# A change to a kernel

A Trainium2 kernel in raw Bass. Each change is traced through the code before it is run; then its result is given, and at the end why.

## The inputs

From the reference program:

~~~python
D_MODEL = 1024
BATCH = 1
SEQ = 512
DEPTH = 2
MLA_HEADS = 8
MLA_Q_LORA = 256
MLA_KV_LORA = 128
MLA_NOPE = 64
MLA_ROPE = 32
MLA_V = 64
SWA_HEADS = 8
SWA_KV_HEADS = 2
SWA_HEAD_DIM = 64
SWA_WINDOW = 128
SB_HEADS = 8
SB_HEAD_DIM = 64
D_FF = 4 * D_MODEL
BLOCK = 128
ROPE_THETA = 10000.0
EPS = 1e-6
N_BRANCHES = 3
MIX_A = MLA_HEADS * MLA_V
MIX_B = SWA_HEADS * SWA_HEAD_DIM
MIX_C = SB_HEADS * SB_HEAD_DIM
SPLIT_SIZES = (
    MLA_Q_LORA, MLA_KV_LORA, MLA_ROPE,
    SWA_HEADS * SWA_HEAD_DIM, SWA_KV_HEADS * SWA_HEAD_DIM, SWA_KV_HEADS * SWA_HEAD_DIM,
    SB_HEADS * SB_HEAD_DIM, SB_HEADS * SB_HEAD_DIM, SB_HEADS * SB_HEAD_DIM,
    N_BRANCHES * D_MODEL,
)
IN_WIDTH = sum(SPLIT_SIZES)
SPLIT_POINTS = [int(v) for v in np.cumsum(SPLIT_SIZES)[:-1]]
kernel_name = "hybrid_mla_swa_sinks_stickbreak_gated"
_drawn_inputs = setup_inputs
def setup_inputs(seed: int = 0) -> dict:
    key = jax.random.key(seed)
    ks = jax.random.split(key, 24)
    f32 = jnp.float32
    def dense(k, fan_in, fan_out):
        return jax.random.normal(k, (DEPTH, fan_in, fan_out), f32) * fan_in ** -0.5
    def gain(k, n):
        return 1.0 + 0.05 * jax.random.normal(k, (DEPTH, n), f32)
    x = jax.random.normal(ks[0], (BATCH, SEQ, D_MODEL), f32)
    start = jax.random.randint(ks[1], (BATCH, 1), 0, 1024, dtype=jnp.int32)
    positions = start + jnp.arange(SEQ, dtype=jnp.int32)[None, :]
    return {
        "x": x,
        "positions": positions,
        "g_mix_pre": gain(ks[2], D_MODEL),
        "w_in": dense(ks[3], D_MODEL, IN_WIDTH),
        "b_gate": 0.02 * jax.random.normal(ks[4], (DEPTH, N_BRANCHES * D_MODEL), f32),
        "g_q_lat": gain(ks[5], MLA_Q_LORA),
        "g_kv_lat": gain(ks[6], MLA_KV_LORA),
        "w_uq": dense(ks[7], MLA_Q_LORA, MLA_HEADS * (MLA_NOPE + MLA_ROPE)),
        "w_ukv": dense(ks[8], MLA_KV_LORA, MLA_HEADS * (MLA_NOPE + MLA_V)),
        "swa_sinks": 0.5 * jax.random.normal(ks[9], (DEPTH, SWA_HEADS), f32),
        "w_o_mla": dense(ks[10], MIX_A, D_MODEL),
        "w_o_swa": dense(ks[11], MIX_B, D_MODEL),
        "w_o_sb": dense(ks[12], MIX_C, D_MODEL),
        "w_out": dense(ks[13], D_MODEL, D_MODEL),
        "g_mix_post": gain(ks[14], D_MODEL),
        "g_mlp_pre": gain(ks[15], D_MODEL),
        "w_up": dense(ks[16], D_MODEL, D_FF),
        "w_down": dense(ks[17], D_FF, D_MODEL),
        "g_mlp_post": gain(ks[18], D_MODEL),
    }
def setup_inputs(seed=0):
    import zlib
    import numpy as np
    out = dict(_drawn_inputs(seed))
    spreads = {}
    factors = {'b_gate': 7.508, 'g_q_lat': 5.988, 'g_kv_lat': 3.084, 'swa_sinks': 7.632}
    for name, (base, spread) in spreads.items():
        noise = np.random.default_rng([zlib.crc32(name.encode()), seed]).standard_normal(out[name].shape)
        drawn = base * np.exp(spread * noise) if base else spread * noise
        out[name] = __import__('jax').numpy.asarray(drawn.astype(out[name].dtype))
    for name, factor in factors.items():
        out[name] = (out[name] * factor).astype(out[name].dtype)
    return out
~~~

## The kernel

This version passes the check below. Parts that the changes do not touch are left out, as marked.

~~~python
from contextlib import ExitStack
import concourse.bass as bass
import numpy as np
from concourse import mybir
ALU = mybir.AluOpType
ACT = mybir.ActivationFunctionType
F32 = mybir.dt.float32
F32R = mybir.dt.float32r
I32 = mybir.dt.int32
P = 128
DEPTH, D, SEQ = 2, 1024, 512
HEADS, HEAD = 8, 64
ROPE_DIM, Q_LORA, KV_LORA = 32, 256, 128
# ... lines 14 to 95 left out
IDENT, SWAP, NEG_TRI, NEG_ONE, ONE, MASK_CAUSAL, MASK_PREV, MASK_STRICT, NEG_PART, TRI01 = range(10)
# ... lines 97 to 111 left out
CAUSAL_COLS, BANDED_COLS = 1280, 896
# ... lines 113 to 121 left out
        self.sem, self.per, self.now = sem, per, now
    def __call__(self, n):
        return self.sem, self.per * self.now[0] + n
def trunk(nc, A_x, A_pos, A_w, A_vec, A_const, A_trig, A_first, out):
    x_spill = nc.dram_tensor("x_spill", (P, KT, SEQ), F32).ap()
    now = [0]
    with ExitStack() as ctx:
        at = [nc.sbuf_base + (-nc.sbuf_base) % 32]
        def place(name, shape, dt, offset=None):
            size = int(np.prod(shape[1:])) * 4
            if offset is None:
                offset = at[0]
                at[0] += size + (-size) % 32
            return nc.alloc_sbuf_tensor_at(name, shape, dt, offset=offset)
# ... lines 136 to 143 left out
        cst = place("cst", [P, 9, P], F32R)
# ... lines 145 to 150 left out
        def vec(i, rows=slice(0, P), layer=None):
# ... lines 152 to 156 left out
        r1 = at[0]
        at[0] += 49152
        o_hi = [place("o_hi0", [P, PAIRS, SEQ], F32R, r1)]
        o_lo = [place("o_lo0", [P, PAIRS, SEQ], F32R, r1 + 8192)]
        side_raw = place("side_raw", [P, 2, CH], F32, r1 + 8192)
        side_lo = place("side_lo", [P, 2, CH], F32R, r1 + 8192)
        side_hi = place("side_hi", [P, 2, CH], F32R, r1 + 24576)
        mix = place("mix", [P, KT, SEQ], F32, r1 + 32768)
        u_hi = [place("u_hi0", [P, KT, SEQ], F32R, r1)]
        u_lo = [place("u_lo0", [P, KT, SEQ], F32R, r1 + 16384)]
        y = place("y", [P, KT, SEQ], F32, r1 + 32768)
# ... lines 168 to 179 left out
        mv_hi = place("mv_hi", [P, NB, PAIRS, 3, HEAD], F32R, r2 + 28672)
        mv_lo = place("mv_lo", [P, NB, PAIRS, 3, HEAD], F32R, r2 + 28672 + 12288)
# ... lines 182 to 204 left out
        rs02, rst2, rstd2 = (place(n, [P, 2, SEQ], F32, r1 + 4096 * i)
                             for i, n in enumerate(("rs02", "rst2", "rstd2")))
        cst_f = place("cst_f", [P, N_CONST], F32, r1)
        pos_i = place("pos_i", [P, SEQ], I32, r1 + 16384 + 14336)
# ... lines 209 to 219 left out
        bmx = [place("bmx0", [P, SEQ], F32R, r1 + 16384 + 14336), place("bmx1", [P, SEQ], F32R, r3 + 10752)]
# ... lines 221 to 227 left out
        rstd = place("rstd", [P, SEQ], F32, r3 + 12288)
        rsq = place("rsq", [P, SEQ], F32, r3 + 14336)
        hf = place("hf", [P, 3, SEQ], F32, r3 + 16384)
        gate = place("gate", [P, 2, SEQ], F32, r3 + 20480)
        relu = place("relu", [P, 2, SEQ], F32, r2 + 32768)
        usq = place("usq", [P, 2, SEQ], F32, r3 + 18432)
# ... lines 234 to 241 stand in the diff
        mqf = place("mqf", [P, SEQ], F32, r1 + 16384 + 14336)
        bank = [ctx.enter_context(nc.psum_tensor(f"bank{i}", [P, SEQ], F32)) for i in range(8)]
        proj, score = bank[0:2], bank[2:5]
        pv_bank, rot_bank, norm_bank = bank[6], bank[7], bank[7]
        side_bank = bank[3]
        band = [[bank[2], bank[3]], [bank[4], bank[5]]]
        stick = [[(bank[2], 0), (bank[3], 0), (bank[4], 0)], [(bank[5], 0), (bank[7], 0), (bank[4], 256)]]
        STICK_COLS = (512, 512, 256)
# ... lines 250 to 262 left out
        def signal(name, per):
            return Signal(sem(name), per, now)
        whi = signal("w_hi_ready", CHUNKS)
        wlo = signal("w_lo_ready", CHUNKS)
        full = signal("tile_full", TILES)
# ... lines 268 to 293 left out
        mq_h = signal("mla_q_hi", 8)
        mq_l = signal("mla_q_lo", 8)
        mk_h = signal("mla_k_hi", 8)
        mk_l = signal("mla_k_lo", 4)
        mv_h = signal("mla_v_hi", 4)
        mv_l = signal("mla_v_lo", 4)
# ... lines 300 to 308 stand in the diff
        rpo_l = signal("rope_out_lo", 5)
        wv_h = signal("swa_v_hi", 1)
        wv_ones = signal("swa_v_ones", 2)
        sbh = signal("sb_in_hi", 12)
        sbl = signal("sb_in_lo", 8)
        score_full = signal("score_full", 60)
# ... lines 315 to 374 left out
        def tile_bank(name):
            return (proj + [side_bank, bank[4]])[slot(name)[0]]
        def k_bank(h):
            return tile_bank(("mla_k", h)) if h else bank[4]
        def k_freed(h):
            return freed(("mla_k", h)) if h else mk_free(1)
        def v_bank(j):
            return (bank[5], bank[7], pv_bank, tile_bank(("mla_v", NB - 1)))[j]
# ... lines 383 to 385 left out
        def free_of(name):
            return freed(name)[0]
# ... lines 388 to 410 left out
        with nc.Block() as block:
# ... lines 412 to 444 left out
            def _(pe):
# ... lines 446 to 473 left out
                def take_bank(name):
                    if slot(name)[1]:
                        pe.wait_ge(free_of(name), slot(name)[1])
# ... lines 477 to 482 left out
                def tile(name, hi, lo, ready=None, halfway=None, cols=ALL):
# ... lines 484 to 486 left out
                    for t in range(KT):
# ... lines 488 to 491 left out
                        mm = three(tile_bank(name)[:, cols], [(weight(c, t), (hi[:, t, cols], lo[:, t, cols]))],
# ... lines 493 to 498 left out
                def three_halves(names, ready, j):
                    def piece(name, t, h):
                        cols = HALVES[h]
                        return three(tile_bank(name)[:, cols],
# ... lines 503 to 519 left out
                def three_tiles(names):
                    for t in range(KT):
# ... lines 522 to 524 left out
                        for name in names:
                            mm = three(tile_bank(name)[:, :], [(weight(C[name], t), (h_hi[:, t, :], h_lo[:, t, :]))],
# ... lines 527 to 529 left out
                def turn(name, of_name, src):
                    pe.wait_ge(*freed(of_name))
                    take_bank(name)
                    for j in range(NB):
                        tok = slice(j * P, (j + 1) * P)
                        mm = pe.matmul(tile_bank(name)[:, tok], src[:, tok], cst[:, IDENT, :].bitcast(F32), start=j == 0,
                                       stop=True, skip_group_check=True)
                    mm.then_inc(full.sem, 1)
                def out_tile(b, t):
# ... lines 539 to 541 left out
                    three(tile_bank(name)[:, :], [(weight(c, 4 * (t % 2) + q), (o_hi[b % 2][:, q, :], o_lo[b % 2][:, q, :]))
                                                  for q in range(PAIRS)]).then_inc(full.sem, 1)
                def causal_mask(to, off, b, mask):
                    if b == 1:
                        return add(to[:, off:off + SEQ].rearrange("p (j q) -> p j q", q=P)[:, 0:NB:NB - 1, :],
                                   cst[:, IDENT, :], cst[:, mask:mask + 1, :].broadcast_to([P, 2, P]))
                    return add(to[:, off:off + P], cst[:, IDENT, :], cst[:, mask, :])
# ... lines 549 to 554 left out
                def less_biggest(n, pieces, banks, biggest_):
                    pe.wait_ge(*mx_all(n + 1))
                    for i, (j, q0, w, b, col) in enumerate(pieces):
                        mm = add(banks[b][:, col:col + w], cst[:, NEG_PART, :], biggest_[:, q0:q0 + w])
# ... lines 559 to 566 left out
                def values(n, pieces, vals):
# ... lines 568 to 570 left out
                    for i, (j, q0, w, b, col) in enumerate(pieces):
                        if pieces is BANDED:
                            s = slice(q0 * 2, q0 * 2 + w)
                            probs = bp_hi[:, s], bp_lo[:, s]
                        else:
                            s = slice(b * SEQ + col, b * SEQ + col + w)
# ... lines 577 to 579 left out
                def mla_q(h):
# ... lines 581 to 584 left out
                    three(tile_bank(("mla_q", h))[:, :], [(weight(c, t), (cqn_hi[:, t, :], cqn_lo[:, t, :]))
# ... lines 586 to 593 left out
                def mla_v(j):
                    c, name = C["mla_v",], ("mla_v", j)
                    s, tok = chunk_at(c), slice(j * P, (j + 1) * P)
# ... lines 597 to 609 left out
                    scores(CAUSAL, [(b, 0) for b in score],
                           lambda j: (mk_hi[:, s, j * P:(j + 1) * P], mk_lo[:, s, j * P:(j + 1) * P]),
                           lambda q0, w: (mq_hi[:, s, q0:q0 + w], mq_lo[:, s, q0:q0 + w]))
                def mla_values(h):
                    if h == 0:
                        pe.wait_ge(*mv_l(NB))
# ... lines 616 to 628 stand in the diff
                    for n, (j, q0, w, b, col) in enumerate(BANDED):
                        for i in range(3):
                            for r in range(2):
                                rows = slice(HEAD * r, HEAD * (r + 1))
                                pe.matmul(band[r][b][:, col:col + w], (wk_lo if i == 2 else wk_hi)[rows, j * P:(j + 1) * P],
                                          (wq_lo if i == 1 else wq_hi)[rows, t, q0:q0 + w], start=col == 0 and i == 0,
                                          stop=i == 2, skip_group_check=True)
                        if n % 2:
                            both = cst[:, MASK_CAUSAL:MASK_PREV + 1, :].rearrange("p a c -> p (a c)")
                            for r in range(2):
                                if b == 0:
                                    mm = add(band[r][0][:, :].rearrange("p (a c) -> p a c", a=2), cst[:, IDENT, :],
                                             both.unsqueeze(1).broadcast_to([P, 2, 2 * P]))
                                else:
                                    add(band[r][1][:, 0:2 * P], cst[:, IDENT, :], both)
                                    mm = add(band[r][1][:, 2 * P:3 * P], cst[:, IDENT, :], cst[:, MASK_CAUSAL, :])
                            mm.then_inc(score_full.sem, 2)
                def stick_scores(p):
# ... lines 647 to 651 left out
                    def piece(n, rows_of):
                        j, q0, w, b, col = CAUSAL[n]
                        key, query = slice(j * P, (j + 1) * P), slice(q0, q0 + w)
                        for i in range(3):
                            for r in rows_of:
                                rows = slice(HEAD * r, HEAD * (r + 1))
# ... lines 658 to 669 left out
                def stick_tail(h):
                    pe.wait_ge(*sp_l(h + 1))
                    for n, (j, q0, w, b, col) in enumerate(CAUSAL):
# ... lines 673 to 675 left out
                        for (j2, q2, w2, b2, col2) in CAUSAL:
# ... lines 677 to 680 left out
                            s = slice(b2 * SEQ + col2, b2 * SEQ + col2 + w2)
                            add(o, cst[:, m, :], sp_hi[:, s])
                            add(o, cst[:, m, :], sp_lo[:, s])
                        if n != 1:
                            causal_mask(to, off, b, MASK_STRICT).then_inc(tail_full.sem, 1)
                def stick_values(h):
# ... lines 687 to 690 left out
                    for i, (j, q0, w, b, col) in enumerate(CAUSAL):
                        s = slice(b * SEQ + col, b * SEQ + col + w)
# ... lines 693 to 711 left out
                pe.matmul(bank[2][:, :], cst[:, ONE, :], cst[:, 0:4, :], start=True, stop=True,
                          skip_group_check=True).then_inc(warmed, 1)
                for now[0] in range(DEPTH):
# ... lines 715 to 732 left out
                    for h in range(HEADS):
# ... lines 734 to 738 left out
                            tile(("swa_q", 0), h_hi, h_lo)
                        mla_values(h)
                        between = (lambda: mla_shift(h + 1)) if h + 1 < HEADS else None
                        if h + 3 < HEADS:
                            tile(("gate", 0, h + 3), h_hi, h_lo, None, between)
                        elif h == HEADS - 3:
# ... lines 745 to 756 stand in the diff
                    pe.wait_ge(*o_l(PAIRS))
                    for t in range(PAIRS):
                        n = 2 * t
                        if t:
                            band_values(n - 1)
                        out_tile(0, n)
# ... lines 763 to 770 stand in the diff
                        if t + 1 < PAIRS:
                            band_scores(t + 1)
                    stick_scores(0)
                    band_values(HEADS - 1)
                    tile(("stick_vt", 0), h_hi, h_lo)
                    for p in range(PAIRS):
# ... lines 777 to 825 left out
            def _(act):
                LN_EXP = "natural_log_exp_and_others"
                def split(c):
# ... lines 829 to 833 left out
                    act.activation(chunk_in(gc, w_hi, side_hi)[:, 0:w], chunk_in(gc, raw, side_raw)[:, 0:w], ACT.Copy)\
                       .then_inc(whi.sem, 1)
                def table_sin(n, to, i, rows):
                    act.wait_ge(angle_set, n)
                    act.activation(to[rows, :], tab[rows, i, :], ACT.Sin, scale=trig[rows, 4 * i + 3:4 * i + 4])\
# ... lines 839 to 849 left out
                def guess(n, to, src, bias, scale, square=None):
                    act.activation(to, src, ACT.Ln, bias=bias, scale=scale).then_inc(rs_guess.sem, 1)
                    act.wait_ge(*rs_guess(n + 1))
                    act.activation(to, to, ACT.Exp, scale=-0.5).then_inc(rs_guess.sem, 1)
# ... lines 854 to 860 left out
                def tile_ready(name):
                    act.wait_ge(*full(T[name] + 1))
                def next_in(t, gain, cols=ALL):
                    act.activation(h_hi[:, t, cols], x[:, t, cols], ACT.Copy, scale=gain)\
# ... lines 865 to 867 left out
                def soft_out(n):
                    to, rows = dn[0:HEAD, :], slice(HEAD, P)
                    if n < HEADS:
                        if n % 2:
                            to, rows = dn[HEAD:P, :], slice(0, HEAD)
# ... lines 873 to 881 left out
                    act.activation(to, to, ACT.Exp, scale=-1.0).then_inc(den_inv.sem, 1)
                def band_hi(n):
                    soft_hi(HEADS + n, bs_f[n % 2][:, :], bp_hi[:, :])
                def sink_exp(n):
# ... lines 886 to 888 left out
                    act.activation(dn[HEAD:P, :], bmxr[n % 2][HEAD:P, :].bitcast(F32), ACT.Exp, scale=-1.0,
                                   bias=vec(V_SINK + head, slice(HEAD, P))).then_inc(sink_e.sem, 1)
                def out_hi(n):
                    b, q = n // 2 // PAIRS, n // 2 % PAIRS
                    act.wait_ge(*pv_free(n + 1))
                    act.activation(o_hi[b][:, q, :], of[:, :], ACT.Copy).then_inc(o_h.sem, 1)
                def soft_exp(n):
                    if n < HEADS:
                        to, banks, widths, scale = s_f, score, STICK_COLS, float((HEAD + ROPE_DIM) ** -0.5)
                    else:
                        to, banks, widths, scale = bs_f[n % 2], band[n % 2], (SEQ, BANDED_COLS - SEQ), 1.0
                    if n:
                        act.wait_ge(*p_l(n if n <= HEADS else n - 1))
                    for b, w in enumerate(widths):
                        act.wait_ge(*shift(banks_of(n) + b + 1))
                        act.activation(to[:, b * SEQ:b * SEQ + w], banks[b][:, 0:w], ACT.Exp, scale=scale)\
                           .then_inc(p_exp.sem, 1)
                def soft_hi(n, src, dst):
# ... lines 907 to 909 left out
                    act.activation(dst, src, ACT.Copy).then_inc(p_h.sem, 1)
                def mla_q(h):
                    act.wait_ge(*mq_f(h + 1))
                    act.activation(mq_hi[:, h % 2, :], mqf[:, :], ACT.Copy).then_inc(mq_h.sem, 1)
                    if h % 2 == 0:
                        tile_ready(("mla_k", h))
                        for s in range(2):
                            act.activation(mk_hi[0:HEAD, s, :], k_bank(h)[HEAD * s:HEAD * (s + 1), :],
                                           ACT.Copy).then_inc(mk_h.sem, 1)
                    split(C["mla", h] + 2)
                def mla_v(j):
                    tile_ready(("mla_v", j))
                    act.activation(mv_hi[:, j, :, 0:3:2, :],
                                   v_bank(j)[:, :].rearrange("p (q r d) -> p q r d", q=PAIRS, r=2), ACT.Copy)\
                       .then_inc(mv_h.sem, 1)
# ... lines 925 to 932 stand in the diff
                def stick_in(p, i):
                    name = ("stick", p, i)
                    if i < 2:
                        if p:
                            split(C[name] + 2)
                        act.wait_ge(*freed(name))
                        src = tmp[:, :]
                    else:
                        tile_ready(name)
                        act.activation(sb_v[p % 2][:, :, :, 0:HEAD],
                                       tile_bank(name)[:, :].rearrange("p (j r d) -> p j r d", j=NB, r=2), ACT.Copy)\
                           .then_inc(sbh.sem, 1)
                        return
                    act.activation(stick_in_hi(p, i), src, ACT.Copy).then_inc(sbh.sem, 1)
# ... lines 947 to 954 left out
                def stick_hi(h):
# ... lines 956 to 958 left out
                    act.activation(sp_hi[:, :], fb[h % 2][:, :], ACT.Copy).then_inc(sp_h.sem, 1)
# ... lines 960 to 966 left out
                def stick_probs_hi(h):
                    act.wait_ge(*a_exp(3 * h + 3))
                    act.wait_ge(*pv_full(2 * HEADS + h))
                    act.activation(p_hi[:, :], fb[h % 2][:, :], ACT.Copy).then_inc(p_h.sem, 1)
                def stick_part(h):
# ... lines 972 to 974 left out
                    act.activation(ra[HEAD * (h % 2):HEAD * (h % 2 + 1), :], pv_bank[0:HEAD, :], ACT.Copy)                       .then_inc(sbo_part.sem, 1)
                def stick_out(p):
                    act.wait_ge(*sbo(2 * p + 2))
                    act.activation(o_hi[0][:, p, :], ra[:, :], ACT.Copy).then_inc(sbo_h.sem, 1)
                def gate_soft(t):
                    to = mix[:, t, :]
                    act.wait_ge(*freed(("gate", 0, t)))
                    act.activation(to, to, ACT.Exp, scale=-1.0, bias=less_b(t)).then_inc(gate_step.sem, 1)
# ... lines 983 to 985 left out
                    act.activation(to, to, ACT.Exp, scale=-1.0).then_inc(mix_gate.sem, 1)
# ... lines 987 to 989 left out
                def mix_high(t):
                    act.wait_ge(*mix_add(KT + t + 1))
                    act.activation(mix_hi[:, t, :], mix[:, t, :], ACT.Copy).then_inc(mix_h.sem, 1)
                def up(g):
                    for t in range(KT):
# ... lines 995 to 999 left out
                        if g < GROUPS - 1:
                            tile_ready(name)
# ... lines 1002 to 1004 left out
                            act.activation(relu[:, n % 2, :], tile_bank(name)[:, :], ACT.Relu).then_inc(free_of(name), 1)
# ... lines 1006 to 1012 left out
                def out_part(t, h):
                    name = ("out", t, h) if t >= HALF else ("out", t)
                    cols = cols_of(t, h)
                    tile_ready(name)
                    square(POST, t, tile_bank(name), h)
                    act.activation(y[:, t, cols], tile_bank(name)[:, cols], ACT.Copy, scale=vec(V_POST + t))\
                       .then_inc(free_of(name), 1)
                def down_part(t, h):
# ... lines 1021 to 1023 left out
                    act.activation(y[:, t, cols], y[:, t, cols], ACT.Copy, scale=vec(V_MPOST + t))
                def first_high(i):
                    act.wait_ge(first_loaded[i], 16)
                    act.activation(first(w_hi, i), first(raw, i), ACT.Copy).then_inc(first_hi, 1)
# ... lines 1028 to 1046 left out
                act.sem_inc(whi.sem, 3)
                x_square(KT - 1)
                split(3)
                table_sin(1, tab[:, 3, :], 3, slice(HEAD, P))
                act.wait_ge(const_loaded, 16)
                act.wait_ge(warmed, 1)
                act.activation(cst[:, :, :], cst_f[:, 0:9 * P].rearrange("p (a c) -> p a c", a=9), ACT.Copy)\
                   .then_inc(const_set, 1)
                act.activation(tri01[:, :], cst_f[:, TRI01 * P:(TRI01 + 1) * P], ACT.Copy).then_inc(const_set, 1)
# ... lines 1056 to 1058 left out
                for now[0] in range(DEPTH):
                    for i in range(3):
                        tile_ready(("latent", i))
                        act.activation(cf[:, i, :], tile_bank(("latent", i))[:, :], ACT.Copy)\
                           .then_inc(free_of(("latent", i)), 1)
# ... lines 1064 to 1076 left out
                    for i, to in enumerate((cqn_hi[:, 0, :], cqn_hi[:, 1, :], ckn_hi[:, :])):
                        act.wait_ge(*hf_set(i + 1))
                        act.activation(to, hf[:, i, :], ACT.Copy).then_inc(lat_h.sem, 1)
                    act.wait_ge(*kr_sum(1))
                    for s in range(2):
                        act.activation(mk_hi[HEAD:P, s, :], ra[HEAD:P, :], ACT.Copy).then_inc(kr_hi.sem, 1)
                    mla_q(0)
                    act.wait_ge(*kr_lo(1))
                    act.activation(mk_lo[HEAD:P, 1, :], mk_lo[HEAD:P, 0, :], ACT.Copy).then_inc(kr_lo.sem, 1)
# ... lines 1086 to 1125 left out
                    act.activation(wv_hi[:, :, :, 0:HEAD],
                                   tile_bank(("swa_v",))[:, :].rearrange("p (j v d) -> p j v d", j=NB, v=2),
                                   ACT.Copy).then_inc(wv_h.sem, 1)
# ... lines 1129 to 1287 left out
            def _(dve):
# ... lines 1289 to 1305 left out
                def angle(i):
                    step(dve.tensor_scalar(tab[:, i, :], ang, PI_BELOW, -PI_BELOW, ALU.min, ALU.max))
                    dve.sem_inc(angle_set, 1)
                def angle_ahead(i):
# ... lines 1310 to 1315 left out
                    dve.sem_inc(angle_set, 1)
                def split(c):
# ... lines 1318 to 1322 left out
                    dve.tensor_tensor(chunk_in(gc, w_lo, side_lo)[:, 0:w], chunk_in(gc, raw, side_raw)[:, 0:w],
                                      chunk_in(gc, w_hi, side_hi)[:, 0:w].bitcast(F32), ALU.subtract).then_inc(wlo.sem, 1)
# ... lines 1325 to 1337 left out
                def newton(n, total, count, start, t, to):
                    dve.scalar_tensor_tensor(out=t, in0=t, scalar=-0.5 / count, in1=total,
                                             op0=ALU.mult, op1=ALU.mult).then_inc(rs_step.sem, 1)
                    dve.wait_ge(*rs_step(2 * n + 1))
                    dve.scalar_tensor_tensor(out=to, in0=t, scalar=1.5, in1=start,
                                             op0=ALU.add, op1=ALU.mult).then_inc(rs_step.sem, 1)
                    dve.wait_ge(*rs_step(2 * n + 2))
                def norm_refine(j, h=0):
                    n, cols = SUM_OF[j, h], ALL if j == MPRE else HALVES[h]
                    dve.wait_ge(*rs_guess(2 * n + 2))
                    dve.tensor_tensor(rst[:, cols], rs0[:, cols], rs0[:, cols], ALU.mult).then_inc(rs_square.sem, 1)
                    dve.wait_ge(*rs_square(n + 1))
                    newton(n, sum_bank(h)[:, cols], D, rs0[:, cols], rst[:, cols], rstd[:, cols])
                def next_lo(t, n, gain, cols=ALL):
                    dve.wait_ge(*hhi(n))
                    dve.scalar_tensor_tensor(out=h_lo[:, t, cols], in0=x[:, t, cols], scalar=gain,
                                             in1=h_hi[:, t, cols].bitcast(F32), op0=ALU.mult,
                                             op1=ALU.subtract).then_inc(hlo.sem, 2 if cols is ALL else 1)
                def residual(p, h, n0, then):
                    cols, n1, pairs = HALVES[h], n0 + KT // 2 * h, KT // 2
                    def scaled_pair(q):
# ... lines 1359 to 1361 left out
                        dve.tensor_tensor(hf[:, 0:2, HALVES[q % 2]], y[:, 2 * q:2 * q + 2, cols], both, ALU.mult)\
# ... lines 1363 to 1383 left out
                def tile_ready(name):
                    dve.wait_ge(*full(T[name] + 1))
                def scaled(name, to, scale=1.0):
                    tile_ready(name)
                    if scale == 1.0:
                        ins = dve.tensor_tensor(to, tile_bank(name)[:, :], rstd_x[:, :], ALU.mult)
                    else:
                        ins = dve.scalar_tensor_tensor(out=to, in0=tile_bank(name)[:, :], scalar=scale, in1=rstd_x[:, :],
                                                       op0=ALU.mult, op1=ALU.mult)
                    ins.then_inc(free_of(name), 1)
                def probs_lo(n, src, hi, lo):
                    dve.wait_ge(*p_h(n + 1))
                    dve.tensor_tensor(lo, src, hi.bitcast(F32), ALU.subtract).then_inc(p_l.sem, 1)
# ... lines 1397 to 1417 left out
                def soft_out(n):
                    dve.wait_ge(*den_inv(2 * n + 2))
                    rows = slice(HEAD * (n % 2), HEAD * (n % 2 + 1))
                    if n > 1:
                        dve.wait_ge(*o_l(n // 2))
                    own = rows if n < HEADS else slice(0, HEAD)
                    dve.tensor_tensor(of[rows, :], pv_bank[own, :], dn[own, :], ALU.mult)\
                       .then_inc(pv_free.sem, 1)
                def out_lo(n):
# ... lines 1427 to 1429 left out
                    dve.tensor_tensor(o_lo[b][:, q, :], of[:, :], o_hi[b][:, q, :].bitcast(F32), ALU.subtract)\
                       .then_inc(o_l.sem, 1)
                def mla_q(h):
                    name = ("mla_q", h)
                    tile_ready(name)
                    if h:
                        dve.wait_ge(*mq_l(h))
                    dve.tensor_tensor(mqf[:, :], tile_bank(name)[:, :], QPE, ALU.mult).then_inc(mq_f.sem, 1)
                    dve.wait_ge(*mq_f(h + 1))
                    dve.sem_inc(free_of(name), 1)
                def mla_qk(h):
                    dve.wait_ge(*mq_h(h + 1))
                    dve.tensor_tensor(mq_lo[:, h % 2, :], mqf[:, :], mq_hi[:, h % 2, :].bitcast(F32), ALU.subtract)\
                       .then_inc(mq_l.sem, 1)
                    if h % 2 == 0:
                        keys = k_bank(h)
                        dve.wait_ge(*mk_h(h + 1))
                        dve.tensor_tensor(mk_lo[0:HEAD, 0, :], keys[0:HEAD, :], mk_hi[0:HEAD, 0, :].bitcast(F32),
                                          ALU.subtract).then_inc(mk_l.sem, 1)
                        dve.wait_ge(*mk_h(h + 2))
                        dve.tensor_tensor(mk_lo[0:HEAD, 1, :], keys[HEAD:P, :], mk_hi[0:HEAD, 1, :].bitcast(F32),
                                          ALU.subtract).then_inc(k_freed(h)[0], 1)
                    split(C["mla", h] + 2)
                def mla_v(j):
                    dve.wait_ge(*mv_h((j + 1) % NB + 1))
                    ins = dve.tensor_tensor(mv_lo[:, j, :, 0:3:2, :],
                                            v_bank(j)[:, :].rearrange("p (q r d) -> p q r d", q=PAIRS, r=2),
                                            mv_hi[:, j, :, 0:3:2, :].bitcast(F32), ALU.subtract)
                    ins.then_inc(mv_l.sem, 1)
                    if j == NB - 1:
                        dve.wait_ge(*mv_l(1))
                        dve.sem_inc(free_of(("mla_v", j)), 1)
# ... lines 1462 to 1486 stand in the diff
                    dve.wait_ge(*rpo_h(n + 1))
                    dve.tensor_tensor(dst, ra[:, :], hi.bitcast(F32), ALU.subtract).then_inc(rpo_l.sem, 1)
                def band_biggest(n):
                    biggest(HEADS + n, [BANDED[0], BANDED[2], BANDED[1], BANDED[3]], band[n % 2],
                            bmx[n % 2], vec(V_SINK + n // 2 + 4 * (n % 2)))
                def band_den(n):
                    dve.wait_ge(*pv_full(HEADS + n + 1))
                    dve.wait_ge(*sink_e(n + 1))
                    dve.tensor_tensor(dn[HEAD:P, :], pv_bank[HEAD:P, :], dn[HEAD:P, :], ALU.add).then_inc(den.sem, 1)
                def band_lo(n):
                    probs_lo(HEADS + n, bs_f[n % 2][:, :], bp_hi[:, :], bp_lo[:, :])
                def mixed(t):
                    name = ("o", 0, t)
                    tile_ready(name)
                    dve.wait_ge(*mix_gate(t + 1))
                    dve.tensor_tensor(mix[:, t, :], tile_bank(name)[:, :], mix[:, t, :], ALU.mult)\
                       .then_inc(free_of(name), 1)
# ... lines 1504 to 1507 left out
                def stick_in_low(p, i):
                    dve.wait_ge(*sbh(3 * p + i + 1))
                    dve.tensor_tensor(stick_in_lo(p, i), tmp[:, :], stick_in_hi(p, i).bitcast(F32), ALU.subtract)\
                       .then_inc(sbl.sem, 1)
                def stick_v_low(p):
                    name, v = ("stick", p, 2), sb_v[p % 2]
                    dve.wait_ge(*sbh(3 * p + 3))
                    dve.tensor_tensor(v[:, :, :, HEAD:P], tile_bank(name)[:, :].rearrange("p (j r d) -> p j r d", j=NB, r=2),
                                      v[:, :, :, 0:HEAD].bitcast(F32), ALU.subtract).then_inc(free_of(name), 1)
# ... lines 1517 to 1532 left out
                def stick_lo(h):
                    dve.wait_ge(*sp_h(h + 1))
                    dve.tensor_tensor(sp_lo[:, :], fb[h % 2][:, :], sp_hi[:, :].bitcast(F32), ALU.subtract)\
                       .then_inc(sp_l.sem, 1)
                def stick_sum(h):
                    rows = slice(HEAD * (h % 2), HEAD * (h % 2 + 1))
                    dve.wait_ge(*sbo_part(h + 1))
                    dve.tensor_tensor(ra[rows, :], pv_bank[HEAD:P, :], ra[rows, :], ALU.add).then_inc(sbo.sem, 1)
                    dve.wait_ge(*sbo(h + 1))
                    dve.sem_inc(pv_free.sem, 1)
                def stick_out(p):
                    dve.wait_ge(*sbo_h(p + 1))
                    dve.tensor_tensor(o_lo[0][:, p, :], ra[:, :], o_hi[0][:, p, :].bitcast(F32), ALU.subtract)\
# ... lines 1546 to 1550 left out
                def gated(b, t):
                    name = ("o", b, t)
                    tile_ready(name)
# ... lines 1554 to 1558 left out
                    dve.tensor_tensor(g, tile_bank(name)[:, :], g, ALU.mult).then_inc(free_of(name), 1)
                def mix_low(t):
                    dve.wait_ge(*mix_h(t + 1))
                    dve.tensor_tensor(mix_lo[:, t, :], mix[:, t, :], mix_hi[:, t, :].bitcast(F32), ALU.subtract)\
                       .then_inc(mix_l.sem, 1)
                def up(g):
                    for t in range(KT):
# ... lines 1566 to 1568 left out
                        if g == 1 and t == 4:
                            norm_refine(MPRE)
                            dve.tensor_tensor(rsq[:, :], rstd[:, :], rstd[:, :], ALU.mult).then_inc(rsq_set.sem, 1)
                        if g == GROUPS - 1:
                            tile_ready(name)
                            dve.wait_ge(*u_s(n - 1))
                            dve.wait_ge(*u_h(n - 1))
                            dve.scalar_tensor_tensor(out=relu[:, n % 2, :], in0=tile_bank(name)[:, :], scalar=0.0,
                                                     in1=rstd[:, :], op0=ALU.max, op1=ALU.mult).then_inc(free_of(name), 1)
# ... lines 1578 to 1580 left out
                        dve.tensor_tensor(usq[:, n % 2, :], relu[:, n % 2, :], relu[:, n % 2, :], ALU.mult)\
# ... lines 1582 to 1584 left out
                        dve.tensor_tensor(u_lo[g % 2][:, t, :], usq[:, n % 2, :], u_hi[g % 2][:, t, :].bitcast(F32),
                                          ALU.subtract).then_inc(u_l.sem, 1)
                        if g == 0:
                            gather(MPRE, t)
                def down(g):
                    for t in range(KT):
                        name = ("down", g, t)
                        split(C[name] + 2)
                        tile_ready(name)
                        if g == 0:
                            ins = dve.tensor_copy(y[:, t, :], tile_bank(name)[:, :])
                        else:
                            dve.wait_ge(*freed(("down", g - 1, t)))
                            ins = dve.tensor_tensor(y[:, t, :], tile_bank(name)[:, :], y[:, t, :], ALU.add)
                        ins.then_inc(free_of(name), 1)
                        if g == GROUPS - 2:
                            dve.wait_ge(*freed(name))
                            dve.wait_ge(*rsq_set(1))
                            dve.tensor_tensor(y[:, t, :], y[:, t, :], rsq[:, :], ALU.mult).then_inc(y_rsq.sem, 1)
                def down_part(t, h):
                    g = GROUPS - 1
                    name, cols = (("down", g, t, h) if t >= HALF else ("down", g, t)), cols_of(t, h)
                    tile_ready(name)
                    dve.wait_ge(*y_rsq(t + 1))
                    dve.tensor_tensor(y[:, t, cols], tile_bank(name)[:, cols], y[:, t, cols], ALU.add)\
                       .then_inc(free_of(name), 1)
                    gather(MPOST, t, h)
                now[0] = 0
                dve.memset(cst[:, 0:5, :].bitcast(F32), 1.0).then_inc(ones_set, 1)
                dve.wait_ge(vec_loaded, 16)
                for l in range(DEPTH):
                    n = KT
                    dve.tensor_scalar(b_less[:, l * n:(l + 1) * n], vec_all[:, l * VECS + V_GATE:l * VECS + V_GATE + n],
                                      -1.0, None, ALU.mult).then_inc(bias_less, 1)
# ... lines 1619 to 1637 left out
                dve.sem_inc(wlo.sem, 3)
# ... lines 1639 to 1646 left out
                for now[0] in range(DEPTH):
# ... lines 1648 to 1658 left out
                    dve.scalar_tensor_tensor(out=csq[:, 0, :], in0=xsq[:, 0, :], scalar=EPS * Q_LORA / D, in1=csq[:, 0, :],
                                             op0=ALU.mult, op1=ALU.add).then_inc(c_sum.sem, 1)
                    dve.wait_ge(*c_sq(3))
                    dve.scalar_tensor_tensor(out=csq[:, 2, :], in0=xsq[:, 0, :], scalar=EPS * KV_LORA / D, in1=csq[:, 2, :],
                                             op0=ALU.mult, op1=ALU.add).then_inc(c_sum.sem, 1)
# ... lines 1664 to 1669 left out
                    def latent_scaled(i):
                        dve.scalar_tensor_tensor(out=hf[:, i, :], in0=cf[:, i, :], scalar=vec(V_Q + i),
                                                 in1=rstd2[:, i // 2, :], op0=ALU.mult, op1=ALU.mult).then_inc(hf_set.sem, 1)
                    def latent_lo(i, lo, hi):
                        dve.wait_ge(*lat_h(i + 1))
                        dve.tensor_tensor(lo, hf[:, i, :], hi.bitcast(F32), ALU.subtract).then_inc(lat_l.sem, 1)
                    tile_ready(("latent", 3))
                    kr_bank = tile_bank(("latent", 3))
                    dve.tensor_tensor(tmp[:, :], tab[:, 3, :], rstd_x[:, :], ALU.mult).then_inc(kr_part.sem, 1)
                    dve.wait_ge(*kr_part(1))
                    dve.tensor_tensor(rb[:, :], kr_bank[:, :], tmp[:, :], ALU.mult).then_inc(free_of(("latent", 3)), 1)
# ... lines 1681 to 1695 left out
                    dve.tensor_tensor(ra[HEAD:P, :], rb[0:HEAD, :], rb[HEAD:P, :], ALU.add).then_inc(kr_sum.sem, 1)
                    mla_q(0)
                    dve.wait_ge(*kr_hi(1))
                    dve.tensor_tensor(mk_lo[HEAD:P, 0, :], ra[HEAD:P, :], mk_hi[HEAD:P, 0, :].bitcast(F32),
                                      ALU.subtract).then_inc(kr_lo.sem, 1)
# ... lines 1701 to 1712 left out
                    for h in range(HEADS):
# ... lines 1714 to 1748 left out
                        if h == HEADS - 3:
                            if now[0] == 0:
                                dve.wait_ge(setup_act, 5)
                            dve.tensor_tensor(cos_r, COS, rstd_x[:, :], ALU.mult).then_inc(trig_r.sem, 1)
                            dve.tensor_tensor(sin_r, SIN, rstd_x[:, :], ALU.mult).then_inc(trig_r.sem, 1)
# ... lines 1754 to 1757 left out
                    dve.tensor_tensor(wv_lo[:, :, :, 0:HEAD],
                                      tile_bank(("swa_v",))[:, :].rearrange("p (j v d) -> p j v d", j=NB, v=2),
                                      wv_hi[:, :, :, 0:HEAD].bitcast(F32), ALU.subtract).then_inc(free_of(("swa_v",)), 1)
# ... lines 1761 to 1933 left out
            def _(pool):
# ... lines 1935 to 1949 left out
                for now[0] in range(DEPTH):
# ... lines 1951 to 1963 left out
                    pool.memset(wv_hi[:, :, :, HEAD:P].bitcast(F32), 1.0).then_inc(wv_ones.sem, 1)
                    pool.memset(wv_lo[:, :, :, HEAD:P].bitcast(F32), 0.0).then_inc(wv_ones.sem, 1)
                    for n in range(HEADS, 2 * HEADS):
                        band_maximum(n)
                    for h in range(HEADS):
# ... lines 1969 to 1973 left out
                        for off in (0, 512, 896, 1024):
                            to = fb[h % 2][:, off:off + P]
                            pool.tensor_tensor(to, to, tri01[:, :], ALU.mult).then_inc(z_mask.sem, 1)
# ... lines 1977 to 2006 left out
    both = [np.concatenate([64 * t + r(64), 64 * (t + 4) + r(64)]) for t in range(PAIRS)]
# ... lines 2008 to 2068 left out
~~~

## The check

Each version is built for the chip and then run in the instruction-level simulator with its race detector on. The run must end, and the outputs must be finite and agree with the reference within bounds. A version can fail by a data race, a semaphore race, a deadlock, NaN or inf, wrong values, a read of memory that it has not written, or a refusal by the build. The simulator fills memory that was never written with NaN and refuses most reads of bytes that still belong to an earlier tile.

## Change 1, to the kernel above

~~~diff
--- before.py
+++ after.py
@@ -234,8 +234,7 @@
         cf = place("cf", [P, 3, SEQ], F32, r1 + 16384)
         ra = place("ra", [P, SEQ], F32, r1 + 16384 + 6144)
         rb = place("rb", [P, SEQ], F32, r1 + 16384 + 8192)
-        rp_hi = place("rp_hi", [P, SEQ], F32R, r1 + 16384 + 10240)
-        rp_lo = place("rp_lo", [P, SEQ], F32R, r1 + 16384 + 12288)
+        turned_rows = place("turned_rows", [P, SEQ], F32, r1 + 16384 + 10240)
         tables = [place(f"tt{i}", [P, SEQ], F32, r1 + 16384 + (10240, 12288, 2048)[i]) for i in range(3)]
         cos_r, sin_r = cf[:, 1, :], cf[:, 2, :]
         COS, SIN, QPE = (tab[:, i, :] for i in range(3))
@@ -300,9 +299,8 @@
         mk_free = signal("first_key_out", 1)
         mv_ones = signal("mla_v_ones", 2)
         trig_r = signal("trig_scaled", 2)
-        rp_h = signal("rope_in_hi", 5)
-        rp_l = signal("rope_in_lo", 5)
-        rot = signal("rotated", 5)
+        rp_turned = signal("rope_rows_turned", 20)
+        rp_own = signal("rope_own", 5)
         rot_used = signal("rot_used", 5)
         rp_sum = signal("rope_sum", 5)
         rpo_h = signal("rope_out_hi", 5)
@@ -616,13 +614,6 @@
                         pe.wait_ge(*mv_ones(2))
                     own = slice(h % 2, h % 2 + 2)
                     values(h, CAUSAL, lambda j: (mv_hi[:, j, h // 2, own, :], mv_lo[:, j, h // 2, own, :]))
-                def rotate(n):
-                    pe.wait_ge(*rp_l(n + 1))
-                    if n:
-                        pe.wait_ge(*rot_used(n))
-                    pe.matmul(rot_bank[:, :], cst[:, SWAP, :], rp_hi[:, :], start=True, stop=False)
-                    pe.matmul(rot_bank[:, :], cst[:, SWAP, :], rp_lo[:, :], start=False, stop=True)\
-                      .then_inc(rot.sem, 1)
                 def band_scores(t):
                     pe.wait_ge(*rpo_l(t + 2))
                     pe.wait_ge(*p_exp(banks_of(HEADS + 2 * t)))
@@ -745,12 +736,9 @@
                             tile(("swa_k",), h_hi, h_lo, None, between)
                         elif h == HEADS - 2:
                             tile(("swa_vt",), h_hi, h_lo, None, between)
-                            rotate(0)
                     turn(("swa_v",), ("swa_vt",), vt_at(None))
-                    rotate(1)
                     tile(("swa_q", 1), h_hi, h_lo)
                     band_scores(0)
-                    rotate(2)
                     tile(("swa_q", 2), h_hi, h_lo)
                     pe.wait_ge(*freed(("swa_v",)))
                     pe.wait_ge(*wv_ones(2))
@@ -763,8 +751,6 @@
                         band_shift(n)
                         out_tile(0, n + 1)
                         band_shift(n + 1)
-                        if t < 2:
-                            rotate(t + 3)
                         if t + 1 < PAIRS:
                             tile((("swa_q", 3), ("stick", 0, 0), ("stick", 0, 1))[t], h_hi, h_lo)
                         band_values(n)
@@ -925,8 +911,12 @@
                 def rope(n, name, scale):
                     tile_ready(name)
                     if n:
-                        act.wait_ge(*rot(n))
-                    act.activation(rp_hi[:, :], tile_bank(name)[:, :], ACT.Copy, scale=scale).then_inc(rp_h.sem, 1)
+                        act.wait_ge(*rot_used(n))
+                    quarter = HEAD // 2
+                    for g in range(4):
+                        other = slice(quarter * (g ^ 1), quarter * (g ^ 1) + quarter)
+                        act.activation(turned_rows[quarter * g:quarter * (g + 1), :], tile_bank(name)[other, :], ACT.Copy,
+                                       scale=scale).then_inc(rp_turned.sem, 1)
                 def rope_out(n, dst):
                     act.wait_ge(*rp_sum(n + 1))
                     act.activation(dst, ra[:, :], ACT.Copy).then_inc(rpo_h.sem, 1)
@@ -1462,25 +1452,18 @@
                 def mla_biggest(h):
                     biggest(h, CAUSAL, score, mx)
                 def rope_in(n, name, scale):
-                    dve.wait_ge(*rp_h(n + 1))
-                    if n:
-                        dve.wait_ge(*rot(n))
-                    if scale == 1.0:
-                        dve.tensor_tensor(rp_lo[:, :], tile_bank(name)[:, :], rp_hi[:, :].bitcast(F32), ALU.subtract)\
-                           .then_inc(rp_l.sem, 1)
-                    else:
-                        dve.scalar_tensor_tensor(out=rp_lo[:, :], in0=tile_bank(name)[:, :], scalar=scale,
-                                                 in1=rp_hi[:, :].bitcast(F32), op0=ALU.mult, op1=ALU.subtract)\
-                           .then_inc(rp_l.sem, 1)
+                    tile_ready(name)
                     if n:
                         dve.wait_ge(*rpo_l(n))
                     dve.scalar_tensor_tensor(out=ra[:, :], in0=tile_bank(name)[:, :], scalar=scale, in1=cos_r,
-                                             op0=ALU.mult, op1=ALU.mult).then_inc(free_of(name), 1)
+                                             op0=ALU.mult, op1=ALU.mult).then_inc(rp_own.sem, 1)
+                    dve.wait_ge(*rp_own(n + 1))
+                    dve.wait_ge(*rp_turned(4 * n + 4))
+                    dve.sem_inc(free_of(name), 1)
                 def rope_turn(n, name, dst, hi):
-                    dve.wait_ge(*rot(n + 1))
                     if n:
                         dve.wait_ge(*rp_sum(n))
-                    dve.tensor_tensor(rb[:, :], rot_bank[:, :], sin_r, ALU.mult).then_inc(rot_used.sem, 1)
+                    dve.tensor_tensor(rb[:, :], turned_rows[:, :], sin_r, ALU.mult).then_inc(rot_used.sem, 1)
                     dve.wait_ge(*rot_used(n + 1))
                     dve.wait_ge(*freed(name))
                     dve.tensor_tensor(ra[:, :], ra[:, :], rb[:, :], ALU.add).then_inc(rp_sum.sem, 1)
~~~

### Trace

1. Hunks in order.
 - Placement: `rp_hi` and `rp_lo` (2048 bytes each, at r1+26624 and r1+28672) go. `turned_rows`, F32, takes r1+26624.
 - Signals: `rp_h`, `rp_l` and `rot` go. `rp_turned` (20 per layer) and `rp_own` (5) come.
 - PE: `rotate` and its five calls go, so `rot_bank` (bank 7) loses a writer.
 - ACT `rope`: four quarter copies from the tile bank into `turned_rows`, behind `rot_used(n)`.
 - DVE `rope_in`: no low part, starts at `tile_ready`, frees the tile by a later `sem_inc`.
 - DVE `rope_turn`: reads `turned_rows` instead of `rot_bank`, with no `rot` wait.

2. Placement. `turned_rows` is [P, 512] F32, 2048 bytes, the same bytes `rp_hi` had. The table tt0 also lies there, and `side_hi` begins at r1+24576. Is the first write of a layer as late as before? The old n=0 copy waited for `tile_ready(name)` only, and so does the new one, at the same point of the ACT queue. The bytes meet no earlier writer than before. Nothing new is placed, so space does not grow.

3. Row permutation. With `quarter = HEAD // 2 = 32`, g=0 writes rows 0:32 from 32:64. Then g=1 writes 32:64 from 0:32, g=2 writes 64:96 from 96:128, and g=3 writes 96:128 from 64:96. All 128 rows are filled. The packing `np.concatenate([64 * t + r(64), 64 * (t + 4) + r(64)])` puts two heads of 64 rows in a tile, so exchanging halves of 32 inside each head is the expected rotation. Whether the old SWAP matrix carried a sign is in the left-out constants. The sine table has a per-row factor, `scale=trig[rows, 4 * i + 3:4 * i + 4]`, which can hold it. No printed line shows an error here.

4. Operand legality. ScalarE may read PSUM and write SBUF. Start partitions are 0, 32, 64 and 96 with 32 rows each. The passing code already moves rows between partitions in an activation (`k_bank(h)[HEAD * s:...]` into `mk_hi[0:HEAD, ...]`). The destination is plain F32, read by a DVE multiply as F32. On DVE, `turned_rows` and `sin_r` both start at partition 0.

5. Counts of `rp_turned`. Trip n=0 raises it to 4, and DVE waits for 4*0+4 = 4. Trip n=2 raises it from 8 to 12, with a wait for 12. Trip n=4 ends at 20, the declared `per`, so layer 1 starts at 20 and waits for 24. Can copies of n+1 satisfy the wait of n? ACT holds `rope(n+1)` behind `rot_used(n+1)`, raised by DVE after that wait. Only ACT increments the signal, so no semaphore race.

6. Counts of `rp_own`. Each `rope_in` raises it once, and DVE waits for n+1 directly afterwards. Five per layer matches `signal("rope_own", 5)`. The free count of the tile is raised once per tile, as before, only after both engines' reads are complete: `rp_own(n + 1)` covers DVE, and `rp_turned(4 * n + 4)` covers all four ACT reads. PE therefore cannot refill the bank under a reader.

7. `turned_rows` read in `rope_turn`. The removed wait was `rot(n + 1)`. What orders the read now? `rope_in(n)` waits for `rp_turned(4n+4)` on the DVE queue before `sem_inc(free_of(name), 1)`. `rope_turn(n)` needs the `ra` that `rope_in(n)` made, so it must follow. All four writes are complete by then, and the next overwrite is held by `rot_used(n)`. Both directions are ordered.

8. `ra` and `rb`. `rope_in(n)` keeps `rpo_l(n)`, after the last DVE read of `ra`; that DVE step had waited for ACT's `rpo_h`. `rope_turn` keeps `rp_sum(n)` before writing `rb`, and `freed(name)` before reading `ra`. Those bytes stay ordered.

9. Deadlock. ACT `rope(n)` now needs `rot_used(n)`, a later DVE event than the old `rot(n)`. DVE `rope_turn(n-1)` needs ACT's `rope(n-1)`, which is earlier, plus `rp_sum(n-1)` and the free count. No cycle appears in the printed bodies. The order of the calls between other ACT and DVE work stands in left-out lines, so a cycle through another helper can be neither shown nor excluded.

10. Removed PE waits. `rotate` waited on `rp_l` and `rot_used`. `band_scores(t)` still waits for `rpo_l(t + 2)`, which lies behind the sum and so behind the tile reads. Bank 7 has one user fewer. Any left-out wait on `rot_used(5)` still has its five increments.

11. The tile bank itself. Who reads it, and when? ACT: `tile_ready(name)` followed by four activations reading `tile_bank(name)[other, :]`. DVE: `tile_ready(name)`, then `scalar_tensor_tensor(... in0=tile_bank(name)[:, :] ...)` over all 128 partitions. The old DVE body began with `dve.wait_ge(*rp_h(n + 1))`, so its reads came after ACT's copy was complete. That wait is gone. Its replacement, `rp_turned(4 * n + 4)`, stands after the DVE read and guards only the release.

12. Does any line still order them? For n=0 neither engine has a further wait: both are released by the same `full` increment of PE. DVE reads quadrants 0 to 3 while ACT reads 1, 0, 3, 2, each of 512 columns, so every ACT copy shares a bank and quadrant with the DVE stream. For n=1, ACT waits for `rot_used(1)` and DVE for `rpo_l(1)`. Those are waits on rope 0, and neither puts ACT's reads of tile 1 before or after DVE's. At n=4 it is the same with `rot_used(4)` and `rpo_l(4)`. Four copies also lengthen ACT's stay in the bank.

13. Are two reads harmless? The Trainium skill's PSUM page says they are not: ScalarE and VectorE touching one bank and one 32-partition quadrant together collide, reads against reads included, and readers mostly get wrong data. It asks for a semaphore guard by bank and quadrant. Compare `mla_qk`, where DVE reads `keys[0:HEAD, :]` after `mk_h(h + 1)` while ACT may still read rows 64:128. Those are different quadrants, hence permitted. The new pair has no such separation.

14. Weighing. Bytes, counts, permutation and release close on printed lines. The open fault is the unordered pair of PSUM reads by ACT and DVE of one rope tile's bank, met first at rope 0 of layer 0. It is a bank conflict rather than a byte race, so a detector that looks only at bytes would let it through, and that leaves real room for a pass. A sign in SWAP or a cycle in the left-out call order ranks lower. The forecast is a conflict report on that bank.

Verdict before the run: it fails with a data race (chance of passing: 43 in 100).

### Result

The version failed with a data race.

~~~text
PsumBankConflict: PSUM bank conflict (core 0): DVE READ(bank1) and the earlier Activation READ(bank1) both use PSUM bank 1, partitions 0-31, and nothing orders them: the earlier instruction is Activation instruction #158 and engine DVE is only synchronized with Activation instructions through #152.
Prior Instruction I-10829 : ACT Activation out=[dt.float32@turned_rows_144_set+16384:[[512, 32], [1, 512]]] in=[dt.float32@bank1_set:[[512, 32], [1, 512]], 0, 1, 0] func=ActivationFunctionType.Copy  update:S[rope_rows_turned]++1
Current Instruction I-13537 : DVE TensorScalarPtr wait:S[tile_full]>=29 out=[dt.float32@ra_142_set:[[512, 128], [1, 512]]] in=[dt.float32@bank1_set:[[512, 128], [1, 512]], 1, dt.float32@cf_141_set+512:[[1536, 128], [1, 512]]] op0=AluOpType.mult reverse0=False op1=AluOpType.mult reverse1=False apply_transpose=False is_tensor_scalar_addr=False is_scalar_tensor_tensor=True is_tensor_tensor_scan=False negate_second_output=False  update:S[rope_own]++1
~~~

## Trying a fix

Steps 11 and 12 found this. Activation #158 is the `g=1` copy (output offset 16384 is row 32) reading bank1 partitions 0-31. The DVE multiply waits only for `tile_full>=29`, knowing Activation through #152. The `rp_turned` wait must precede that read.

~~~diff
--- before.py
+++ after.py
@@ -1454,4 +1454,5 @@
                 def rope_in(n, name, scale):
                     tile_ready(name)
+                    dve.wait_ge(*rp_turned(4 * n + 4))
                     if n:
                         dve.wait_ge(*rpo_l(n))
@@ -1459,5 +1460,4 @@
                                              op0=ALU.mult, op1=ALU.mult).then_inc(rp_own.sem, 1)
                     dve.wait_ge(*rp_own(n + 1))
-                    dve.wait_ge(*rp_turned(4 * n + 4))
                     dve.sem_inc(free_of(name), 1)
                 def rope_turn(n, name, dst, hi):
~~~

All four quarter copies are now complete before DVE touches the tile bank, for every rope, and the release still follows both readers. No count or space changes. The moved wait was already in the same body, ahead of `rope_turn(n)`, so it adds no cycle. What remains is what the first fault may have hidden: a sign inside `SWAP`, or an order that a left-out line took from the removed `rotate` waits. A pass is likelier. Chance of passing: 77 in 100.

The patched version passed the check.

The pass confirms the order: all four ACT copies are complete before DVE reads the tile bank. It does not show what a chip does, where the patched version was not run. The patch cures the fault and keeps the change's row copies. It gives up the overlap of ACT's copies with DVE's product into `ra`. The `tile_ready(name)` kept in front is redundant, since `rope` waits for the same tile. The printed lines show no second place to mend.

## Why change 1 failed

The deciding rule is in the Trainium skill's PSUM page: two engines on one bank and one 32-partition quadrant at the same time collide, reads against reads included. Before the change, `dve.wait_ge(*rp_h(n + 1))` put DVE's reads of the tile after ACT's copy. By that page, a chip that overlaps the two reads raises the collision error and mostly returns wrong data.

The trace in hindsight. Steps 11 to 13 decided it: they found the removed `rp_h` wait, the late replacement, and the rule that two reads collide. One index in step 7 is off: the overwrite after `rope_turn(n)` is made by `rope(n+1)`, which waits for `rot_used(n+1)`, as step 5 says, not `rot_used(n)`. Its conclusion stands.

Step 12 on n = 1 and n = 4 rests on the left-out call order: if ACT issued `rope(n)` before `rope_out(n-1)`, DVE's `rpo_l(n)` wait would order the pair. Only n = 0 is proved.

The message settles step 14's doubt whether the detector looks only at bytes. The patched version's pass settles, in the simulator, the sign doubt of step 3 and the cycle doubt of step 9: it keeps the same row exchange and the `rot_used` wait and has neither fault.

To carry over. When a stage that ran after another engine's PSUM read is changed to start from the shared "tile ready" semaphore, check that the two engines' reads of that bank and quadrant are still ordered. A wait placed after the read, before the release, does not order them.
